# A change to a kernel

A Trainium2 kernel in Tile for eight cores. Each change is traced through the code before it is run; then its result is given, and at the end why.

## The inputs

From the reference program:

~~~python
D_MODEL = 1024
BATCH = 1
SEQ = 256
DEPTH = 1
GRID_W = 64
DA_HEADS = 4
DA_HEAD_DIM = 64
DA_V_DIM = 2 * DA_HEAD_DIM
DA_WIDTH = DA_HEADS * DA_V_DIM
Q_BLOCK = 128
ROPE_THETA = 10000.0
NA_HEADS = 8
NA_HEAD_DIM = 64
NA_WIDTH = NA_HEADS * NA_HEAD_DIM
NA_KH_MAX = 8
NA_KW = 16
N_BRANCHES = 2
IN_COLS = 3 * DA_WIDTH + 3 * NA_WIDTH + N_BRANCHES * D_MODEL
IN_SPLITS = (DA_WIDTH, 2 * DA_WIDTH, 3 * DA_WIDTH,
             3 * DA_WIDTH + NA_WIDTH, 3 * DA_WIDTH + 2 * NA_WIDTH,
             3 * DA_WIDTH + 3 * NA_WIDTH)
N_EXPERTS = 32
TOP_K = 4
D_EXPERT = 1024
SWIGLU_ALPHA = 1.702
SWIGLU_LIMIT = 7.0
MOE_BLOCK = 256
LN_EPS = 1e-5
RMS_EPS = 1e-5
DEEPNORM_ALPHA = (2 * DEPTH) ** 0.25
DEEPNORM_BETA = (8 * DEPTH) ** -0.25
kernel_name = "hybrid_diffattn_natten_moe_deepnorm"
~~~

The reference program's inputs, by name, type and shape, before any split over the cores:

~~~text
x: bfloat16 [1, 256, 1024]
w_in: bfloat16 [1, 1024, 5120]
b_in: bfloat16 [1, 5120]
lambda_q1: bfloat16 [1, 64]
lambda_k1: bfloat16 [1, 64]
lambda_q2: bfloat16 [1, 64]
lambda_k2: bfloat16 [1, 64]
subln_g: bfloat16 [1, 128]
rpb: bfloat16 [1, 8, 15, 31]
w_branch_da: bfloat16 [1, 512, 1024]
w_branch_na: bfloat16 [1, 512, 1024]
w_out: bfloat16 [1, 1024, 1024]
ln1_g: bfloat16 [1, 1024]
ln1_b: bfloat16 [1, 1024]
w_router: bfloat16 [1, 1024, 32]
b_router: bfloat16 [1, 32]
w_mlp1: bfloat16 [1, 32, 1024, 2048]
b_mlp1: bfloat16 [1, 32, 2048]
w_mlp2: bfloat16 [1, 32, 1024, 1024]
b_mlp2: bfloat16 [1, 32, 1024]
ln2_g: bfloat16 [1, 1024]
ln2_b: bfloat16 [1, 1024]
~~~

## The kernel

This version passes the check below. Parts that the changes do not touch are left out, as marked.

~~~python
import numpy as np
import concourse.bass as bass
from concourse import mybir
BF = mybir.dt.bfloat16
F32 = mybir.dt.float32
ALU = mybir.AluOpType
ACT = mybir.ActivationFunctionType
AX = mybir.AxisListType
ALL8 = ("core_a", "core_b", "hbm")
GROUPS = [list(range(8))]
ALPHA = float(2.0 ** 0.25)
LAM_INIT = 0.2
EPS = 1e-5
BIG = 512.0
def input_shard_spec():
    return {
        "rpb": (None, ALL8, None, None),
        "w_branch_da": (None, None, ALL8),
        "w_branch_na": (None, None, ALL8),
        "w_out": (None, None, ALL8),
        "w_mlp1": (None, ALL8, None, None),
        "b_mlp1": (None, ALL8, None),
        "w_mlp2": (None, ALL8, None, None),
        "b_mlp2": (None, ALL8, None),
    }
def _consts():
    import ml_dtypes
    P = 128
    ident = np.eye(P, dtype=np.float32)
# ... lines 30 to 37 left out
    pos = np.arange(256, dtype=np.float64).reshape(128, 2).T.reshape(-1)
    inv = 10000.0 ** (-np.arange(0, 64, 2, dtype=np.float64) / 64)
    ang = pos[None, :] * inv[:, None]
    cos = np.tile(np.cos(ang), (4, 1))
    sin = np.tile(np.sin(ang), (4, 1))
# ... lines 43 to 47 left out
    mask = np.concatenate([np.tile(mask[m::2].reshape(32, 32, 2).transpose(0, 2, 1).reshape(32, 64)[::-1], (4, 1)) for m in range(2)], axis=1)
    iota = np.tile(np.arange(256, dtype=np.float32)[None, :], (P, 1))
# ... lines 50 to 55 left out
    return np.concatenate(list(parts.values()), axis=1).astype(ml_dtypes.bfloat16), offs
def kernel(tc, ins, outs):
    nc = tc.nc
    out = outs[0]
    P = 128
# ... lines 61 to 67 left out
    with contextlib.ExitStack() as stack:
        cp = stack.enter_context(tc.sbuf_pool(name="cp", bufs=1))
        w1p = stack.enter_context(tc.sbuf_pool(name="w1p", bufs=18))
        w2p = stack.enter_context(tc.sbuf_pool(name="w2p", bufs=20))
        ysp = stack.enter_context(tc.sbuf_pool(name="ysp", bufs=4))
        tp = stack.enter_context(tc.sbuf_pool(name="tp", bufs=10))
        sp = stack.enter_context(tc.sbuf_pool(name="sp", bufs=2))
        psp = stack.enter_context(tc.psum_pool(name="psp", bufs=8))
        def psum(dt=F32, name="ps"):
            n = 512 if dt == F32 else 1024
            return psp.tile([P, n], dt, name=name, tag="ps")
        x_sb = cp.tile([P, 2, 1024], BF, name="x_sb", tag="tA")
        x = ins["x"]
        nc.sync.dma_start(out=x_sb[:], in_=x[0].rearrange("(p c) d -> p c d", c=2))
        const = cp.tile([P, const_np.shape[1]], BF, name="const")
        ca = offs["perm"][1]
        nc.scalar.dma_start(out=const[:, 0:ca], in_=const_dram[:, 0:ca])
        def cst(n):
            a, b = offs[n]
            return const[:, a:b]
        ident, perm, lst = cst("ident"), cst("perm"), cst("lst")
        w_in = ins["w_in"]
        wda = cp.tile([P, 8, 3, 128], BF, name="wda", tag="tB")
        wna = cp.tile([P, 8, 3, 64], BF, name="wna", tag="tE")
        wgt = cp.tile([P, 8, 2, 128], BF, name="wgt", tag="tC")
# ... lines 93 to 104 left out
        b40 = cp.tile([40, 128], BF, name="b40")
        nc.scalar.dma_start(out=b40[:], in_=b_in[0].rearrange("(h c) -> h c", c=128))
        b80 = cp.tile([80, 64], BF, name="b80")
        nc.scalar.dma_start(out=b80[:], in_=b_in[0].rearrange("(h c) -> h c", c=64))
        bv = cp.tile([P, 192], BF, name="bv")
# ... lines 110 to 113 left out
        toep = cp.tile([P, 4, 66], BF, name="toep")
# ... lines 115 to 117 left out
        lamt = cp.tile([P, 4, 64], BF, name="lamt")
        for i, n in enumerate(["lambda_q1", "lambda_q2", "lambda_k1", "lambda_k2"]):
            nc.gpsimd.dma_start(out=lamt[:, i, :], in_=bass_bcast(ins[n][0:1, :], P))
        subg = cp.tile([P, 1], BF, name="subg")
        nc.gpsimd.dma_start(out=subg[:], in_=ins["subln_g"][0, :].rearrange("(p o) -> p o", o=1))
        wbda = cp.tile([P, 4, 128], BF, name="wbda")
        nc.sync.dma_start(out=wbda[:], in_=ins["w_branch_da"][0].rearrange("(h p) c -> p h c", p=P))
        wbna = cp.tile([64, 8, 128], BF, name="wbna")
        nc.sync.dma_start(out=wbna[:], in_=ins["w_branch_na"][0].rearrange("(h p) c -> p h c", p=64))
        wo = cp.tile([P, 8, 128], BF, name="wo")
        nc.sync.dma_start(out=wo[:], in_=ins["w_out"][0].rearrange("(j p) c -> p j c", p=P))
        wr = cp.tile([P, 8, 32], BF, name="wr")
        nc.gpsimd.dma_start(out=wr[:], in_=ins["w_router"][0].rearrange("(j p) c -> p j c", p=P))
        gb = cp.tile([16, 128], BF, name="gb")
        nc.gpsimd.dma_start(out=gb[0:8, :], in_=ins["ln1_g"][0].rearrange("(j p) -> j p", p=P))
        nc.gpsimd.dma_start(out=gb[8:16, :], in_=ins["ln1_b"][0].rearrange("(j p) -> j p", p=P))
        brt = cp.tile([P, 32], BF, name="brt")
        nc.gpsimd.dma_start(out=brt[:], in_=bass_bcast(ins["b_router"][0:1, :], P))
        gbs = cp.tile([P, 2, 128], BF, name="gbs")
        for i, n in enumerate(["ln1_g", "ln1_b"]):
            nc.gpsimd.dma_start(out=gbs[:, i, :], in_=bass_bcast(ins[n][0].rearrange("(j p) -> j p", p=P)[bass.ds(pp_, 1), :], P))
        b1 = cp.tile([4, 2048], BF, name="b1")
        nc.gpsimd.dma_start(out=b1[:], in_=ins["b_mlp1"][0])
        b2 = cp.tile([4, 1024], BF, name="b2")
        nc.gpsimd.dma_start(out=b2[:], in_=ins["b_mlp2"][0])
        g2 = cp.tile([P, 2, 256], BF, name="g2")
        for i, n in enumerate(["ln2_g", "ln2_b"]):
            src = bass.AP(tensor=ins[n][0:1, 0:1].tensor, offset=0, ap=[[0, 32], [256, 4], [1, 256]])
            nc.gpsimd.dma_start(out=g2[:, i, :], in_=src)
        W1, W2 = ins["w_mlp1"], ins["w_mlp2"]
        w1t, w2t = {}, {}
        flow = []
        def stream(dst, src, size):
            d = nc.sync.dma_start(out=dst, in_=src)
            flow.append((d, size))
            back, i = size, len(flow) - 2
            while i >= 0 and back + flow[i][1] <= 6:
                back += flow[i][1]
                i -= 1
            if i >= 0:
                tc.add_manual_dep(d.ins, flow[i][0].ins.name, mybir.DependencyInfo(mybir.DependencyClass.Sync, mybir.DependencyReason.DATA), reason="bounded queue")
        for e in range(4):
            for j in range(8):
                t = w1p.tile([P, 2048], BF, name="w1t", tag="w1t")
                stream(t[:], W1[0, e, j * P:(j + 1) * P, :], 2)
                w1t[e, j] = t
            for m in range(8):
                t = w2p.tile([P, 1024], BF, name="w2t", tag="w2t")
                stream(t[:], W2[0, e, m * P:(m + 1) * P, :], 1)
                w2t[e, m] = t
        ones = cp.tile([P, 128], BF, name="ones")
        nc.vector.memset(ones[:], 1.0)
        nhalf = cp.tile([P, 2], F32, name="nhalf")
        nc.vector.memset(nhalf[:], -0.5)
        bdf = cp.tile([P, 128], F32, name="bdf")
        nc.gpsimd.tensor_copy(bdf[:], cst("bd"))
        oneh = cp.tile([4, 4, 256], BF, name="oneh")
        nc.vector.memset(oneh[:], 1.0)
        nc.vector.tensor_tensor(out=oneh[:], in0=oneh[:], in1=ident[0:4, 0:4].unsqueeze(2).to_broadcast([4, 4, 256]), op=ALU.mult)
        bias_na = cp.tile([P, 2, 256], BF, name="bias_na")
# ... lines 178 to 187 left out
        ball = cp.tile([P, 40], F32, name="ball")
        nc.vector.tensor_copy(ball[:], pbt[:, 0:40])
        ball64 = cp.tile([64, 80], F32, name="ball64")
        nc.vector.tensor_copy(ball64[:], pbt[0:64, 64:144])
        bcol = cp.tile([P, 6], F32, name="bcol")
# ... lines 193 to 199 left out
        lprod = tp.tile([P, 2, 64], F32, name="lprod", tag="t1k")
        nc.vector.tensor_tensor(out=lprod[:], in0=lamt[:, 0:2, :], in1=lamt[:, 2:4, :], op=ALU.mult)
        lsum = cp.tile([P, 2], F32, name="lsum")
        nc.vector.tensor_reduce(out=lsum[:], in_=lprod[:], axis=AX.X, op=ALU.add)
        lexp = cp.tile([P, 2], F32, name="lexp")
        nc.scalar.activation(lexp[:], lsum[:], ACT.Exp)
        neglam = cp.tile([P, 1], F32, name="neglam")
        nc.vector.scalar_tensor_tensor(out=neglam[:], in0=lexp[:, 1:2], scalar=-LAM_INIT, in1=lexp[:, 0:1], op0=ALU.add, op1=ALU.subtract)
        sg02 = cp.tile([P, 1], F32, name="sg02")
        nc.vector.tensor_scalar(out=sg02[:], in0=subg[:], scalar1=1.0 - LAM_INIT, scalar2=None, op0=ALU.mult)
        xT = cp.tile([P, 8, 256], BF, name="xT", tag="tD")
# ... lines 211 to 217 left out
        xs = cp.tile([P, 256], F32, name="xs")
# ... lines 219 to 223 left out
        qk = tp.tile([P, 2, 256], BF, name="qk", tag="t1k")
# ... lines 225 to 232 left out
        v_sb = cp.tile([P, 2, 192], BF, name="v_sb")
# ... lines 234 to 238 left out
        qn = cp.tile([64, 2, 256], BF, name="qn")
# ... lines 240 to 243 left out
        t1 = tp.tile([P, 2, 256], BF, name="t1", tag="t1k")
        nc.vector.tensor_tensor(out=t1[:], in0=qk[:], in1=cst("cos").unsqueeze(1).to_broadcast([P, 2, 256]), op=ALU.mult)
        t2 = tp.tile([P, 2, 256], BF, name="t2", tag="t1k")
        nc.vector.tensor_tensor(out=t2[:], in0=psr[:].rearrange("p (s t) -> p s t", s=2), in1=cst("sin").unsqueeze(1).to_broadcast([P, 2, 256]), op=ALU.mult)
        kr = tp.tile([P, 256], BF, name="kr", tag="t1k")
        nc.vector.tensor_tensor(out=kr[:], in0=t1[:, 1, :], in1=t2[:, 1, :], op=ALU.add)
        qr = tp.tile([P, 128], BF, name="qr", tag="t1k")
# ... lines 251 to 253 left out
        mx = cp.tile([P, 2], F32, name="mx")
        nmx = cp.tile([P, 2], F32, name="nmx")
        sums = cp.tile([P, 2], F32, name="sums")
        pp = tp.tile([P, 2, 256], BF, name="pp", tag="t1k")
# ... lines 258 to 262 left out
        rs = cp.tile([P, 2], F32, name="rs")
        nc.vector.reciprocal(rs[:], sums[:])
        rl = cp.tile([P, 1], F32, name="rl")
        nc.vector.tensor_tensor(out=rl[:], in0=rs[:, 1:2], in1=neglam[:], op=ALU.mult)
        wa = tp.tile([P, 256], BF, name="wa", tag="t1k")
        nc.vector.tensor_scalar(out=wa[:], in0=pp[:, 0, :], scalar1=rs[:, 0:1], scalar2=None, op0=ALU.mult)
        ww = tp.tile([P, 256], BF, name="ww", tag="t1k")
# ... lines 270 to 273 left out
        wT = tp.tile([P, 2, 128], BF, name="wT", tag="t1k")
# ... lines 275 to 278 left out
        sq = tp.tile([P, 128], F32, name="sq", tag="t1k")
        ssq = cp.tile([P, 1], F32, name="ssq")
        nc.scalar.activation(sq[:], pso[:, 0:128], ACT.Square, accum_out=ssq[:])
        msq = cp.tile([P, 1], F32, name="msq")
        nc.vector.tensor_scalar(out=msq[:], in0=ssq[:], scalar1=1.0 / 128, scalar2=EPS, op0=ALU.mult, op1=ALU.add)
        rr = cp.tile([P, 1], F32, name="rr")
        nc.gpsimd.tensor_tensor(out=rr[:], in0=msq[:], in1=nhalf[:, 0:1], op=ALU.pow)
        oa = tp.tile([P, 128], BF, name="oa", tag="t1k")
        nc.vector.tensor_scalar(out=oa[:], in0=pso[:, 0:128], scalar1=rr[:], scalar2=None, op0=ALU.mult)
        pat = psum(BF, "pat")
        nc.tensor.transpose(pat[:, 0:128], oa[:], ident)
        aT = cp.tile([P, 128], BF, name="aT")
        nc.vector.tensor_scalar(out=aT[:], in0=pat[:, 0:128], scalar1=sg02[:], scalar2=None, op0=ALU.mult)
        aall = cp.tile([P, 8, 128], BF, name="aall")
        with tc.collective(replica_groups=GROUPS, shared_outs=[aall[:]], sems=1) as cc:
            inc = cc.remote_dma_broadcast_einops(aall[:], aT[:], remote_sem=cc.sems[0], repeat="R p f -> S p R f")
            cc.wait_inc(cc.sems[0], inc, acquire=[aall[:]])
        ns = psum(name="ns")
        nmax = cp.tile([P, 2], F32, name="nmax")
        nneg = cp.tile([P, 2], F32, name="nneg")
        nsum = cp.tile([P, 2], F32, name="nsum")
        pn = tp.tile([P, 2, 256], BF, name="pn", tag="t1k")
# ... lines 301 to 308 left out
        nrec = cp.tile([P, 2], F32, name="nrec")
        nc.vector.reciprocal(nrec[:], nsum[:])
        pnn = tp.tile([P, 2, 256], BF, name="pnn", tag="t1k")
# ... lines 312 to 317 left out
        pT = tp.tile([P, 2, 256], BF, name="pT", tag="t1k")
        nc.vector.tensor_copy(pT[:].rearrange("p k q -> p (k q)"), pnt[:, 0:512])
        psnb = psum(name="psnb")
        for k in range(2):
            nc.tensor.matmul(psnb[0:64, 0:256], v_sb[:, k, 128:192], pT[:, k, :], start=(k == 0), stop=(k == 1))
        nbT = tp.tile([64, 256], BF, name="nbT", tag="t1k")
        nc.scalar.copy(nbT[:], psnb[0:64, 0:256])
        nball = cp.tile([64, 8, 256], BF, name="nball", tag="tA")
        with tc.collective(replica_groups=GROUPS, shared_outs=[nball[:]], sems=1) as cc:
            inc = cc.remote_dma_broadcast_einops(nball[:], nbT[:], remote_sem=cc.sems[0], repeat="R p f -> S p R f")
            cc.wait_inc(cc.sems[0], inc, acquire=[nball[:]])
        psg = psum(name="psg")
        for s in range(2):
            for j in range(8):
                nc.tensor.matmul(psg[:, s * 256:(s + 1) * 256], wgt[:, j, s, :], xT[:, j, :], start=(j == 0), stop=(j == 7))
        bgh = cp.tile([P, 2], F32, name="bgh")
        nc.vector.tensor_scalar(out=bgh[:], in0=bcol[:, 4:6], scalar1=0.5, scalar2=None, op0=ALU.mult)
        gth = cp.tile([P, 2, 256], F32, name="gth")
        for s in range(2):
# ... lines 337 to 339 left out
        gbc = cp.tile([P, 2, 8], F32, name="gbc")
        nc.vector.tensor_copy(gbc[:].rearrange("p a j -> p (a j)"), pgb[:, 0:16])
        gw = cp.tile([P, 8, 2, 32], BF, name="gw")
# ... lines 343 to 347 left out
        cgb = cp.tile([P, 2, 32], F32, name="cgb")
        nc.vector.tensor_copy(cgb[:, 0, :], pcg[:, 0:32])
        nc.vector.tensor_tensor(out=cgb[:, 1, :], in0=pcg[:, 32:64], in1=brt[:], op=ALU.add)
        gws = cp.tile([P, 32], F32, name="gws")
# ... lines 352 to 357 left out
        ma = tp.tile([P, 256], F32, name="ma", tag="t1k")
        nc.vector.scalar_tensor_tensor(out=ma[:], in0=gth[:, 0, :], scalar=1.0, in1=psy[:, 0:256], op0=ALU.add, op1=ALU.mult)
        mb_ = tp.tile([P, 256], F32, name="mb_", tag="t1k")
        nc.vector.scalar_tensor_tensor(out=mb_[:], in0=gth[:, 1, :], scalar=1.0, in1=psy[:, 256:512], op0=ALU.add, op1=ALU.mult)
        mg = tp.tile([P, 256], BF, name="mg", tag="t1k")
        nc.vector.tensor_tensor(out=mg[:], in0=ma[:], in1=mb_[:], op=ALU.add)
        mall = cp.tile([P, 8, 256], BF, name="mall", tag="tB")
        with tc.collective(replica_groups=GROUPS, shared_outs=[mall[:]], sems=1) as cc:
            inc = cc.remote_dma_broadcast_einops(mall[:], mg[:], remote_sem=cc.sems[0], repeat="R p f -> S p R f")
            cc.wait_inc(cc.sems[0], inc, acquire=[mall[:]])
        psz = psum(name="psz")
        for j in range(8):
            nc.tensor.matmul(psz[:, 0:256], wo[:, j, :], mall[:, j, :], start=(j == 0), stop=(j == 7))
        zT = tp.tile([P, 256], F32, name="zT", tag="t1k")
        nc.vector.scalar_tensor_tensor(out=zT[:], in0=psz[:, 0:256], scalar=0.5, in1=xs[:], op0=ALU.mult, op1=ALU.add)
        zTb = tp.tile([P, 256], BF, name="zTb", tag="t1k")
        nc.scalar.copy(zTb[:], zT[:])
        psl = psum(name="psl")
        for c in range(2):
            nc.tensor.matmul(psl[:, c * 32:(c + 1) * 32], zT[:, c * P:(c + 1) * P], gws[:], start=True, stop=True)
        pzt = psum(BF, "pzt")
        for c in range(2):
            nc.tensor.transpose(pzt[:, c * 128:(c + 1) * 128], zTb[:, c * P:(c + 1) * P], ident)
        zb = cp.tile([P, 2, 128], BF, name="zb")
        nc.scalar.copy(zb[:].rearrange("p c k -> p (c k)"), pzt[:, 0:256])
        stl = cp.tile([P, 2, 38], F32, name="stl")
        nc.vector.tensor_copy(stl[:, :, 0:32], psl[:, 0:64].rearrange("p (c k) -> p c k", c=2))
        for c in range(2):
            nc.vector.bn_stats(out=stl[:, c, 32:38], in_=pzt[:, c * 128:(c + 1) * 128])
        stall = cp.tile([P, 8, 76], F32, name="stall", tag="tE")
        with tc.collective(replica_groups=GROUPS, shared_outs=[stall[:]], sems=1) as cc:
            inc = cc.remote_dma_broadcast_einops(stall[:], stl[:].rearrange("p c k -> p (c k)"), remote_sem=cc.sems[0], repeat="R p f -> S p R f")
            cc.wait_inc(cc.sems[0], inc, acquire=[stall[:]])
        zall = cp.tile([P, 8, 256], BF, name="zall", tag="tA")
        with tc.collective(replica_groups=GROUPS, shared_outs=[zall[:]], sems=1) as cc:
            inc = cc.remote_dma_broadcast_einops(zall[:], zb[:].rearrange("p c k -> p (c k)"), remote_sem=cc.sems[0], repeat="R p f -> S p R f")
            cc.wait_inc(cc.sems[0], inc, acquire=[zall[:]])
        lraw = tp.tile([P, 2, 32], F32, name="lraw", tag="t1k")
        nc.vector.tensor_reduce(out=lraw[:], in_=stall[:].rearrange("p r (c k) -> p c k r", c=2)[:, :, 0:32, :], axis=AX.X, op=ALU.add)
        mv = cp.tile([P, 2, 2], F32, name="mv")
        st6 = tp.tile([P, 2, 48], F32, name="st6", tag="t1k")
        nc.vector.tensor_copy(st6[:].rearrange("p c (r k) -> p c r k", k=6), stall[:].rearrange("p r (c k) -> p c r k", c=2)[:, :, :, 32:38])
        for c in range(2):
            nc.vector.bn_aggr(out=mv[:, c, :], in_=st6[:, c, :])
        vare = cp.tile([P, 2], F32, name="vare")
        nc.vector.tensor_scalar(out=vare[:], in0=mv[:, :, 1], scalar1=EPS, scalar2=None, op0=ALU.add)
        rstd = cp.tile([P, 2], F32, name="rstd")
        nc.gpsimd.tensor_tensor(out=rstd[:], in0=vare[:], in1=nhalf[:], op=ALU.pow)
        nmu = cp.tile([P, 2], F32, name="nmu")
        nc.vector.tensor_scalar(out=nmu[:], in0=mv[:, :, 0], scalar1=-1.0, scalar2=None, op0=ALU.mult)
        lg = tp.tile([P, 2, 32], F32, name="lg", tag="t1k")
        for c in range(2):
            nc.vector.scalar_tensor_tensor(out=lg[:, c, :], in0=cgb[:, 0, :], scalar=nmu[:, c:c + 1], in1=lraw[:, c, :], op0=ALU.mult, op1=ALU.add)
        lg2 = tp.tile([P, 2, 32], F32, name="lg2", tag="t1k")
        top8 = cp.tile([P, 2, 8], F32, name="top8")
        msk = cp.tile([P, 2, 32], BF, name="msk")
# ... lines 414 to 417 left out
        mk4 = cp.tile([P, 2, 4], BF, name="mk4")
        nc.vector.tensor_copy(mk4[:], msk[:, :, bass.ds(pv_ * 4, 4)])
        nm4 = cp.tile([P, 2, 4], BF, name="nm4")
        nc.vector.tensor_scalar(out=nm4[:], in0=mk4[:], scalar1=-BIG, scalar2=BIG, op0=ALU.mult, op1=ALU.add)
        ppos = psum(name="ppos")
        nc.tensor.matmul(ppos[:, 0:8], lst, mk4[:].rearrange("p c e -> p (c e)"), start=True, stop=False)
        nc.tensor.matmul(ppos[:, 4:8], ones[:], mk4[:, 0, :], start=False, stop=False)
        nc.tensor.matmul(ppos[:, 0:8], ident, nm4[:].rearrange("p c e -> p (c e)"), start=False, stop=True)
        ntop = cp.tile([P, 2], F32, name="ntop")
        nc.vector.tensor_scalar(out=ntop[:], in0=top8[:, :, 0], scalar1=-1.0, scalar2=None, op0=ALU.mult)
        ex = tp.tile([P, 2, 32], F32, name="ex", tag="t1k")
        gu = tp.tile([P, 2, 32], F32, name="gu", tag="t1k")
        gsum = cp.tile([P, 2], F32, name="gsum")
# ... lines 431 to 433 left out
        grec = cp.tile([P, 2], F32, name="grec")
        nc.vector.reciprocal(grec[:], gsum[:])
        gt4 = cp.tile([P, 2, 4], BF, name="gt4")
        for c in range(2):
            nc.vector.tensor_scalar(out=gt4[:, c, :], in0=gu[:, c, bass.ds(pv_ * 4, 4)], scalar1=grec[:, c:c + 1], scalar2=None, op0=ALU.mult)
        xh = cp.tile([P, 2, 8, 128], BF, name="xh", tag="tC")
        for c in range(2):
            nc.vector.tensor_scalar(out=xh[:, c], in0=zall[:].rearrange("p r (c k) -> p c r k", c=2)[:, c], scalar1=nmu[:, c:c + 1], scalar2=rstd[:, c:c + 1], op0=ALU.add, op1=ALU.mult)
        xres = cp.tile([P, 2, 1024], BF, name="xres", tag="tD")
        nc.gpsimd.memset(xres[:], 0.0)
        gbsA = cp.tile([P, 2, 128], F32, name="gbsA")
        nc.vector.tensor_scalar(out=gbsA[:], in0=gbs[:], scalar1=ALPHA, scalar2=None, op0=ALU.mult)
        xsl = tp.tile([P, 2, 128], F32, name="xsl", tag="t1k")
        for c in range(2):
            nc.vector.tensor_scalar(out=xsl[:, c, :], in0=zb[:, c, :], scalar1=nmu[:, c:c + 1], scalar2=rstd[:, c:c + 1], op0=ALU.add, op1=ALU.mult)
        xs2 = tp.tile([P, 2, 128], F32, name="xs2", tag="t1k")
# ... lines 450 to 452 left out
        for c in range(2):
            nc.tensor.transpose(pg4[0:4, c * 128:(c + 1) * 128], gt4[:, c, :], ident)
        g4T = cp.tile([4, 256], BF, name="g4T")
        nc.scalar.copy(g4T[:], pg4[0:4, 0:256])
        part = cp.tile([P, 2, 1024], BF, name="part")
        def moe(C):
            nblk = 4 * C // 128
            S = cp.tile([P, 2, 4, C], BF, name="S")
            nc.vector.tensor_tensor(
                out=S[:].rearrange("p c e s -> p (c e) s"),
                in0=cst("iota")[:, 0:C].unsqueeze(1).to_broadcast([P, 8, C]),
                in1=ppos[:, 0:8].unsqueeze(2).to_broadcast([P, 8, C]),
                op=ALU.is_equal,
            )
            xg = cp.tile([P, 8, 4 * C], BF, name="xg", tag="tB")
            per = 512 // (4 * C) if 4 * C <= 512 else 1
            for j in range(8):
                for n0 in range(0, 4 * C, 512):
                    nn = min(512, 4 * C)
                    if per == 1 or j % per == 0:
                        pxg = psum(name="pxg")
                    o = (j % per) * nn
                    for c in range(2):
                        nc.tensor.matmul(pxg[:, o:o + nn], xh[:, c, j, :], S[:, c].rearrange("p e s -> p (e s)")[:, n0:n0 + nn], start=(c == 0), stop=(c == 1))
                    dst = xg[:, j, n0:n0 + nn]
                    if j % 2 == 0:
                        nc.vector.tensor_scalar(out=dst, in0=pxg[:, o:o + nn], scalar1=gbc[:, 0, j:j + 1], scalar2=gbc[:, 1, j:j + 1], op0=ALU.mult, op1=ALU.add)
                    else:
                        nc.scalar.activation(dst, pxg[:, o:o + nn], ACT.Identity, bias=gbc[:, 1, j:j + 1], scale=gbc[:, 0, j:j + 1])
            SG = cp.tile([P, 2, 4, C], BF, name="SG")
            nc.vector.tensor_tensor(
                out=SG[:].rearrange("p c e s -> p (c e) s"),
                in0=S[:].rearrange("p c e s -> p (c e) s"),
                in1=gt4[:].rearrange("p c e -> p (c e)").unsqueeze(2).to_broadcast([P, 8, C]),
                op=ALU.mult,
            )
            SGT = cp.tile([P, nblk, 256], BF, name="SGT")
            for b in range(nblk):
                psg_ = psum(BF, "psg_")
                for c in range(2):
                    nc.tensor.transpose(psg_[:, c * 128:(c + 1) * 128], SG[:, c].rearrange("p e s -> p (e s)")[:, b * 128:(b + 1) * 128], ident)
                nc.scalar.copy(SGT[:, b, :], psg_[:, 0:256])
            pouts = {}
            def out_start():
                for c in range(2):
                    for hf in range(2):
                        po = psum(name="po")
                        pouts[c, hf] = po
                        nc.tensor.matmul(po[:], ident, xres[:, c, hf * 512:(hf + 1) * 512], start=True, stop=False)
                        nc.tensor.matmul(po[:], g4T[:, c * 128:(c + 1) * 128], b2[:, hf * 512:(hf + 1) * 512], start=False, stop=False)
            def out_add(e, last):
                for hf in range(2):
                    for c in range(2):
                        nc.tensor.matmul(pouts[c, hf][:], SGT[:, e, c * 128:(c + 1) * 128], ysb[e][:, hf * 512:(hf + 1) * 512], start=False, stop=last)
            ysb = {}
            for e in range(4):
                actT = sp.tile([P, 8, C], BF, name="actT", tag="actT")
                hp = [psum(name="hp") for _ in range(4)]
                for j in range(-1, 8):
                    for m in range(8):
                        for gl in range(2):
                            o = ((m % 2) * 2 + gl) * C
                            dst = hp[m // 2][:, o:o + C]
                            if j < 0:
                                lhs = b1[:].rearrange("e (i t) -> e t i", t=2)[:, gl, m * 128:(m + 1) * 128]
                                nc.tensor.matmul(dst, lhs, oneh[:, e, 0:C], start=(m % 2 == 0 and gl == 0), stop=False)
                            else:
                                lhs = w1t[e, j][:].rearrange("p (i t) -> p t i", t=2)[:, gl, m * 128:(m + 1) * 128]
                                nc.tensor.matmul(dst, lhs, xg[:, j, e * C:(e + 1) * C], start=False, stop=(j == 7 and m % 2 == 1 and gl == 1))
                for b in range(4):
                    hv = hp[b][:].rearrange("p (m g s) -> p g m s", m=2, g=2)
                    gl = sp.tile([P, 2, C], BF, name="gl", tag="gl")
                    nc.vector.tensor_scalar(out=gl[:], in0=hv[:, 0], scalar1=7.0, scalar2=None, op0=ALU.min)
                    th = sp.tile([P, 2, C], BF, name="th", tag="th")
                    nc.scalar.activation(th[:], gl[:], ACT.Tanh, scale=0.851)
                    ln = sp.tile([P, 2, C], BF, name="ln", tag="ln")
                    nc.vector.tensor_scalar(out=ln[:], in0=hv[:, 1], scalar1=7.0, scalar2=-7.0, op0=ALU.min, op1=ALU.max)
                    tt = sp.tile([P, 2, C], BF, name="tt", tag="tt")
                    nc.vector.scalar_tensor_tensor(out=tt[:], in0=th[:], scalar=1.0, in1=gl[:], op0=ALU.add, op1=ALU.mult)
                    nc.vector.scalar_tensor_tensor(out=actT[:, 2 * b:2 * b + 2, :], in0=ln[:], scalar=1.0, in1=tt[:], op0=ALU.add, op1=ALU.mult)
                yb = [psum(name="yb") for _ in range(2)]
                for m in range(8):
                    for hf in range(2):
                        nc.tensor.matmul(yb[hf][:], actT[:, m, :], w2t[e, m][:, hf * 512:(hf + 1) * 512], start=(m == 0), stop=(m == 7))
                ysb[e] = ysp.tile([P, 1024], BF, name="ysb", tag="ysb")
                nc.scalar.mul(ysb[e][:, 0:512], yb[0][:], 0.5)
                nc.vector.tensor_scalar(out=ysb[e][:, 512:1024], in0=yb[1][:], scalar1=0.5, scalar2=None, op0=ALU.mult)
                if e == 2:
                    out_start()
                    for i in range(3):
                        out_add(i, False)
            out_add(3, True)
            for hf in range(2):
                nc.scalar.copy(part[:, 0, hf * 512:(hf + 1) * 512], pouts[0, hf][:])
                nc.vector.tensor_copy(part[:, 1, hf * 512:(hf + 1) * 512], pouts[1, hf][:])
        moe(128)
        yr = cp.tile([P, 8, 256], BF, name="yr", tag="tC")
        with tc.collective(replica_groups=GROUPS, shared_outs=[yr[:]], sems=1) as cc:
            inc = cc.remote_dma_broadcast_einops(
                yr[:], part[:], remote_sem=cc.sems[0],
                rearrange="R (S a) c (q f) -> S (a c q) R f", sizes=dict(a=16, q=4))
            cc.wait_inc(cc.sems[0], inc, acquire=[yr[:]])
        py = psum(name="py")
        for r in range(8):
            nc.tensor.matmul(py[:, 0:256], ident, yr[:, r, :], start=(r == 0), stop=(r == 7))
        stt = cp.tile([P, 2], F32, name="stt")
        sqd = tp.tile([P, 256], F32, name="sqd", tag="t1k")
# ... lines 560 to 563 left out
        mv2 = cp.tile([P, 2], F32, name="mv2")
        nc.vector.tensor_copy(mv2[:], pst[:, 0:2])
        nvar = cp.tile([P, 1], F32, name="nvar")
        nc.vector.scalar_tensor_tensor(out=nvar[:], in0=mv2[:, 0:1], scalar=mv2[:, 0:1], in1=mv2[:, 1:2], op0=ALU.mult, op1=ALU.subtract)
        ve2 = cp.tile([P, 1], F32, name="ve2")
        nc.vector.tensor_scalar(out=ve2[:], in0=nvar[:], scalar1=-1.0, scalar2=EPS, op0=ALU.mult, op1=ALU.add)
        rs2 = cp.tile([P, 1], F32, name="rs2")
        nc.gpsimd.tensor_tensor(out=rs2[:], in0=ve2[:], in1=nhalf[:, 0:1], op=ALU.pow)
        o1 = tp.tile([P, 256], F32, name="o1", tag="t1k")
        nc.vector.tensor_scalar(out=o1[:], in0=py[:, 0:256], scalar1=mv2[:, 0:1], scalar2=rs2[:], op0=ALU.subtract, op1=ALU.mult)
        o2 = tp.tile([P, 256], F32, name="o2", tag="t1k")
        nc.vector.tensor_tensor(out=o2[:], in0=o1[:], in1=g2[:, 0, :], op=ALU.mult)
        o3 = tp.tile([P, 256], BF, name="o3", tag="t1k")
        nc.vector.tensor_tensor(out=o3[:], in0=o2[:], in1=g2[:, 1, :], op=ALU.add)
        oall = cp.tile([P, 8, 256], BF, name="oall", tag="tD")
        with tc.collective(replica_groups=GROUPS, shared_outs=[oall[:]], sems=1) as cc:
            inc = cc.remote_dma_broadcast_einops(oall[:], o3[:], remote_sem=cc.sems[0], repeat="R p f -> S p R f")
            cc.wait_inc(cc.sems[0], inc, acquire=[oall[:]])
        ov = out[0].rearrange("(r t) (q f) -> (t q) r f", r=8, q=4)
        nc.sync.dma_start(out=ov, in_=oall[:])
def bass_bcast(ap, n):
    return ap.to_broadcast([n, ap.shape[1]])
~~~

## The check

Each version is built for the chip and then run in the instruction-level simulator with its race detector on. The run must end, and the outputs must be finite and agree with the reference within bounds. A version can fail by a data race, a semaphore race, a deadlock, NaN or inf, wrong values, a read of memory that it has not written, or a refusal by the build. The simulator fills memory that was never written with NaN and refuses most reads of bytes that still belong to an earlier tile. Tile gives a tile its slot at its first write; tiles of one tag take their slots in the order in which the code first writes them, while other ready work may be reordered; a deadlock over slots is found when the kernel is built.

## Change 1, to the kernel above

~~~diff
--- before.py
+++ after.py
@@ -67,9 +67,9 @@
     import contextlib
     with contextlib.ExitStack() as stack:
         cp = stack.enter_context(tc.sbuf_pool(name="cp", bufs=1))
-        w1p = stack.enter_context(tc.sbuf_pool(name="w1p", bufs=18))
-        w2p = stack.enter_context(tc.sbuf_pool(name="w2p", bufs=20))
-        ysp = stack.enter_context(tc.sbuf_pool(name="ysp", bufs=4))
+        w1p = stack.enter_context(tc.sbuf_pool(name="w1p", bufs=1))
+        w2p = stack.enter_context(tc.sbuf_pool(name="w2p", bufs=1))
+        ap_ = stack.enter_context(tc.sbuf_pool(name="ap", bufs=1))
         tp = stack.enter_context(tc.sbuf_pool(name="tp", bufs=10))
         sp = stack.enter_context(tc.sbuf_pool(name="sp", bufs=2))
         psp = stack.enter_context(tc.psum_pool(name="psp", bufs=8))
@@ -145,10 +145,25 @@
             src = bass.AP(tensor=ins[n][0:1, 0:1].tensor, offset=0, ap=[[0, 32], [256, 4], [1, 256]])
             nc.gpsimd.dma_start(out=g2[:, i, :], in_=src)
         W1, W2 = ins["w_mlp1"], ins["w_mlp2"]
-        w1t, w2t = {}, {}
+        NW1, NW2 = 19, 16
+        w1b = [w1p.tile([P, 2048], BF, name=f"w1b{i}") for i in range(NW1)]
+        w2b = [w2p.tile([P, 1024], BF, name=f"w2b{i}") for i in range(NW2)]
+        order = []
+        for e in range(4):
+            order += [(1, e, j) for j in range(8)] + [(2, e, m) for m in range(8)]
+        early = sum(1 for k, e, j in order if e < 2) + NW1 - 16
+        def w1t(e, j):
+            return w1b[(e * 8 + j) % NW1]
+        def w2t(e, m):
+            return w2b[(e * 8 + m) % NW2]
+        def load(k, e, j):
+            if k == 1:
+                return nc.sync.dma_start(out=w1t(e, j)[:], in_=W1[0, e, j * P:(j + 1) * P, :])
+            return nc.sync.dma_start(out=w2t(e, j)[:], in_=W2[0, e, j * P:(j + 1) * P, :])
         flow = []
-        def stream(dst, src, size):
-            d = nc.sync.dma_start(out=dst, in_=src)
+        for k, e, j in order[:early]:
+            d = load(k, e, j)
+            size = 2 if k == 1 else 1
             flow.append((d, size))
             back, i = size, len(flow) - 2
             while i >= 0 and back + flow[i][1] <= 6:
@@ -156,15 +171,6 @@
                 i -= 1
             if i >= 0:
                 tc.add_manual_dep(d.ins, flow[i][0].ins.name, mybir.DependencyInfo(mybir.DependencyClass.Sync, mybir.DependencyReason.DATA), reason="bounded queue")
-        for e in range(4):
-            for j in range(8):
-                t = w1p.tile([P, 2048], BF, name="w1t", tag="w1t")
-                stream(t[:], W1[0, e, j * P:(j + 1) * P, :], 2)
-                w1t[e, j] = t
-            for m in range(8):
-                t = w2p.tile([P, 1024], BF, name="w2t", tag="w2t")
-                stream(t[:], W2[0, e, m * P:(m + 1) * P, :], 1)
-                w2t[e, m] = t
         ones = cp.tile([P, 128], BF, name="ones")
         nc.vector.memset(ones[:], 1.0)
         nhalf = cp.tile([P, 2], F32, name="nhalf")
@@ -290,9 +296,6 @@
         aT = cp.tile([P, 128], BF, name="aT")
         nc.vector.tensor_scalar(out=aT[:], in0=pat[:, 0:128], scalar1=sg02[:], scalar2=None, op0=ALU.mult)
         aall = cp.tile([P, 8, 128], BF, name="aall")
-        with tc.collective(replica_groups=GROUPS, shared_outs=[aall[:]], sems=1) as cc:
-            inc = cc.remote_dma_broadcast_einops(aall[:], aT[:], remote_sem=cc.sems[0], repeat="R p f -> S p R f")
-            cc.wait_inc(cc.sems[0], inc, acquire=[aall[:]])
         ns = psum(name="ns")
         nmax = cp.tile([P, 2], F32, name="nmax")
         nneg = cp.tile([P, 2], F32, name="nneg")
@@ -323,9 +326,11 @@
         nbT = tp.tile([64, 256], BF, name="nbT", tag="t1k")
         nc.scalar.copy(nbT[:], psnb[0:64, 0:256])
         nball = cp.tile([64, 8, 256], BF, name="nball", tag="tA")
-        with tc.collective(replica_groups=GROUPS, shared_outs=[nball[:]], sems=1) as cc:
-            inc = cc.remote_dma_broadcast_einops(nball[:], nbT[:], remote_sem=cc.sems[0], repeat="R p f -> S p R f")
-            cc.wait_inc(cc.sems[0], inc, acquire=[nball[:]])
+        with tc.collective(replica_groups=GROUPS, shared_outs=[aall[:], nball[:]], sems=2) as cc:
+            inc1 = cc.remote_dma_broadcast_einops(aall[:], aT[:], remote_sem=cc.sems[0], repeat="R p f -> S p R f")
+            inc2 = cc.remote_dma_broadcast_einops(nball[:], nbT[:], remote_sem=cc.sems[1], repeat="R p f -> S p R f")
+            cc.wait_inc(cc.sems[0], inc1, acquire=[aall[:]])
+            cc.wait_inc(cc.sems[1], inc2, acquire=[nball[:]])
         psg = psum(name="psg")
         for s in range(2):
             for j in range(8):
@@ -378,25 +383,24 @@
         pzt = psum(BF, "pzt")
         for c in range(2):
             nc.tensor.transpose(pzt[:, c * 128:(c + 1) * 128], zTb[:, c * P:(c + 1) * P], ident)
-        zb = cp.tile([P, 2, 128], BF, name="zb")
-        nc.scalar.copy(zb[:].rearrange("p c k -> p (c k)"), pzt[:, 0:256])
-        stl = cp.tile([P, 2, 38], F32, name="stl")
+        msgc = cp.tile([P, 408], BF, name="msgc")
+        zb = msgc[:, 0:256].rearrange("p (c k) -> p c k", c=2)
+        stl = msgc[:, 256:408].bitcast(F32).rearrange("p (c k) -> p c k", c=2)
+        nc.scalar.copy(msgc[:, 0:256], pzt[:, 0:256])
         nc.vector.tensor_copy(stl[:, :, 0:32], psl[:, 0:64].rearrange("p (c k) -> p c k", c=2))
         for c in range(2):
             nc.vector.bn_stats(out=stl[:, c, 32:38], in_=pzt[:, c * 128:(c + 1) * 128])
-        stall = cp.tile([P, 8, 76], F32, name="stall", tag="tE")
-        with tc.collective(replica_groups=GROUPS, shared_outs=[stall[:]], sems=1) as cc:
-            inc = cc.remote_dma_broadcast_einops(stall[:], stl[:].rearrange("p c k -> p (c k)"), remote_sem=cc.sems[0], repeat="R p f -> S p R f")
-            cc.wait_inc(cc.sems[0], inc, acquire=[stall[:]])
-        zall = cp.tile([P, 8, 256], BF, name="zall", tag="tA")
-        with tc.collective(replica_groups=GROUPS, shared_outs=[zall[:]], sems=1) as cc:
-            inc = cc.remote_dma_broadcast_einops(zall[:], zb[:].rearrange("p c k -> p (c k)"), remote_sem=cc.sems[0], repeat="R p f -> S p R f")
-            cc.wait_inc(cc.sems[0], inc, acquire=[zall[:]])
+        call = cp.tile([P, 8, 408], BF, name="call", tag="tA")
+        with tc.collective(replica_groups=GROUPS, shared_outs=[call[:]], sems=1) as cc:
+            inc = cc.remote_dma_broadcast_einops(call[:], msgc[:], remote_sem=cc.sems[0], repeat="R p f -> S p R f")
+            cc.wait_inc(cc.sems[0], inc, acquire=[call[:]])
+        zall = call[:, :, 0:256]
+        stall = call[:].bitcast(F32)[:, :, 128:204]
         lraw = tp.tile([P, 2, 32], F32, name="lraw", tag="t1k")
-        nc.vector.tensor_reduce(out=lraw[:], in_=stall[:].rearrange("p r (c k) -> p c k r", c=2)[:, :, 0:32, :], axis=AX.X, op=ALU.add)
+        nc.vector.tensor_reduce(out=lraw[:], in_=stall.rearrange("p r (c k) -> p c k r", c=2)[:, :, 0:32, :], axis=AX.X, op=ALU.add)
         mv = cp.tile([P, 2, 2], F32, name="mv")
         st6 = tp.tile([P, 2, 48], F32, name="st6", tag="t1k")
-        nc.vector.tensor_copy(st6[:].rearrange("p c (r k) -> p c r k", k=6), stall[:].rearrange("p r (c k) -> p c r k", c=2)[:, :, :, 32:38])
+        nc.vector.tensor_copy(st6[:].rearrange("p c (r k) -> p c r k", k=6), stall.rearrange("p r (c k) -> p c r k", c=2)[:, :, :, 32:38])
         for c in range(2):
             nc.vector.bn_aggr(out=mv[:, c, :], in_=st6[:, c, :])
         vare = cp.tile([P, 2], F32, name="vare")
@@ -422,7 +426,16 @@
         ppos = psum(name="ppos")
         nc.tensor.matmul(ppos[:, 0:8], lst, mk4[:].rearrange("p c e -> p (c e)"), start=True, stop=False)
         nc.tensor.matmul(ppos[:, 4:8], ones[:], mk4[:, 0, :], start=False, stop=False)
+        for c in range(2):
+            nc.tensor.matmul(ppos[:, 8:12], ones[:], mk4[:, c, :], start=False, stop=False)
         nc.tensor.matmul(ppos[:, 0:8], ident, nm4[:].rearrange("p c e -> p (c e)"), start=False, stop=True)
+        cnt = cp.tile([P, 2], F32, name="cnt")
+        nc.vector.tensor_reduce(out=cnt[0:1, 0:1], in_=ppos[0:1, 8:12], axis=AX.X, op=ALU.max)
+        nc.vector.tensor_scalar(out=cnt[0:1, 1:2], in0=cnt[0:1, 0:1], scalar1=64.5, scalar2=None, op0=ALU.is_gt)
+        flag = cp.tile([1, 1], mybir.dt.int32, name="flag")
+        nc.vector.scalar_tensor_tensor(out=flag[:], in0=cnt[0:1, 0:1], scalar=128.5, in1=cnt[0:1, 1:2], op0=ALU.is_gt, op1=ALU.add)
+        pos = cp.tile([P, 8], F32, name="pos")
+        nc.vector.tensor_copy(pos[:], ppos[:, 0:8])
         ntop = cp.tile([P, 2], F32, name="ntop")
         nc.vector.tensor_scalar(out=ntop[:], in0=top8[:, :, 0], scalar1=-1.0, scalar2=None, op0=ALU.mult)
         ex = tp.tile([P, 2, 32], F32, name="ex", tag="t1k")
@@ -438,7 +451,7 @@
             nc.vector.tensor_scalar(out=gt4[:, c, :], in0=gu[:, c, bass.ds(pv_ * 4, 4)], scalar1=grec[:, c:c + 1], scalar2=None, op0=ALU.mult)
         xh = cp.tile([P, 2, 8, 128], BF, name="xh", tag="tC")
         for c in range(2):
-            nc.vector.tensor_scalar(out=xh[:, c], in0=zall[:].rearrange("p r (c k) -> p c r k", c=2)[:, c], scalar1=nmu[:, c:c + 1], scalar2=rstd[:, c:c + 1], op0=ALU.add, op1=ALU.mult)
+            nc.vector.tensor_scalar(out=xh[:, c], in0=zall.rearrange("p r (c k) -> p c r k", c=2)[:, c], scalar1=nmu[:, c:c + 1], scalar2=rstd[:, c:c + 1], op0=ALU.add, op1=ALU.mult)
         xres = cp.tile([P, 2, 1024], BF, name="xres", tag="tD")
         nc.gpsimd.memset(xres[:], 0.0)
         gbsA = cp.tile([P, 2, 128], F32, name="gbsA")
@@ -455,97 +468,135 @@
         g4T = cp.tile([4, 256], BF, name="g4T")
         nc.scalar.copy(g4T[:], pg4[0:4, 0:256])
         part = cp.tile([P, 2, 1024], BF, name="part")
-        def moe(C):
+        def moe(C, base, loads):
             nblk = 4 * C // 128
-            S = cp.tile([P, 2, 4, C], BF, name="S")
+            per = 128 // C
+            for l in loads:
+                load(*l)
+            S = ap_.tile([P, 2, 4, C], BF, name="S", tag="S")
+            if base:
+                pb = cp.tile([P, 8], F32, name="pb")
+                nc.vector.tensor_scalar(out=pb[:], in0=pos[:], scalar1=-float(base), scalar2=None, op0=ALU.add)
+            else:
+                pb = pos
             nc.vector.tensor_tensor(
                 out=S[:].rearrange("p c e s -> p (c e) s"),
                 in0=cst("iota")[:, 0:C].unsqueeze(1).to_broadcast([P, 8, C]),
-                in1=ppos[:, 0:8].unsqueeze(2).to_broadcast([P, 8, C]),
+                in1=pb[:].unsqueeze(2).to_broadcast([P, 8, C]),
                 op=ALU.is_equal,
             )
             xg = cp.tile([P, 8, 4 * C], BF, name="xg", tag="tB")
-            per = 512 // (4 * C) if 4 * C <= 512 else 1
+            jb = 512 // (4 * C)
             for j in range(8):
-                for n0 in range(0, 4 * C, 512):
-                    nn = min(512, 4 * C)
-                    if per == 1 or j % per == 0:
-                        pxg = psum(name="pxg")
-                    o = (j % per) * nn
+                if j % jb == 0:
+                    pxg = psum(name="pxg")
+                o = (j % jb) * 4 * C
+                for c in range(2):
+                    nc.tensor.matmul(pxg[:, o:o + 4 * C], xh[:, c, j, :], S[:, c].rearrange("p e s -> p (e s)"), start=(c == 0), stop=(c == 1))
+                dst = xg[:, j, :]
+                if j % 2 == 0:
+                    nc.vector.tensor_scalar(out=dst, in0=pxg[:, o:o + 4 * C], scalar1=gbc[:, 0, j:j + 1], scalar2=gbc[:, 1, j:j + 1], op0=ALU.mult, op1=ALU.add)
+                else:
+                    nc.scalar.activation(dst, pxg[:, o:o + 4 * C], ACT.Identity, bias=gbc[:, 1, j:j + 1], scale=gbc[:, 0, j:j + 1])
+            SG = ap_.tile([P, 2, 4, C], BF, name="SG", tag="SG")
+            SGT = ap_.tile([P, nblk, 256], BF, name="SGT", tag="SGT")
+            def gated():
+                nc.vector.tensor_tensor(
+                    out=SG[:].rearrange("p c e s -> p (c e) s"),
+                    in0=S[:].rearrange("p c e s -> p (c e) s"),
+                    in1=gt4[:].rearrange("p c e -> p (c e)").unsqueeze(2).to_broadcast([P, 8, C]),
+                    op=ALU.mult,
+                )
+                for b in range(nblk):
+                    psg_ = psum(BF, "psg_")
                     for c in range(2):
-                        nc.tensor.matmul(pxg[:, o:o + nn], xh[:, c, j, :], S[:, c].rearrange("p e s -> p (e s)")[:, n0:n0 + nn], start=(c == 0), stop=(c == 1))
-                    dst = xg[:, j, n0:n0 + nn]
-                    if j % 2 == 0:
-                        nc.vector.tensor_scalar(out=dst, in0=pxg[:, o:o + nn], scalar1=gbc[:, 0, j:j + 1], scalar2=gbc[:, 1, j:j + 1], op0=ALU.mult, op1=ALU.add)
-                    else:
-                        nc.scalar.activation(dst, pxg[:, o:o + nn], ACT.Identity, bias=gbc[:, 1, j:j + 1], scale=gbc[:, 0, j:j + 1])
-            SG = cp.tile([P, 2, 4, C], BF, name="SG")
-            nc.vector.tensor_tensor(
-                out=SG[:].rearrange("p c e s -> p (c e) s"),
-                in0=S[:].rearrange("p c e s -> p (c e) s"),
-                in1=gt4[:].rearrange("p c e -> p (c e)").unsqueeze(2).to_broadcast([P, 8, C]),
-                op=ALU.mult,
-            )
-            SGT = cp.tile([P, nblk, 256], BF, name="SGT")
-            for b in range(nblk):
-                psg_ = psum(BF, "psg_")
-                for c in range(2):
-                    nc.tensor.transpose(psg_[:, c * 128:(c + 1) * 128], SG[:, c].rearrange("p e s -> p (e s)")[:, b * 128:(b + 1) * 128], ident)
-                nc.scalar.copy(SGT[:, b, :], psg_[:, 0:256])
+                        nc.tensor.transpose(psg_[:, c * 128:(c + 1) * 128], SG[:, c].rearrange("p e s -> p (e s)")[:, b * 128:(b + 1) * 128], ident)
+                    nc.scalar.copy(SGT[:, b, :], psg_[:, 0:256])
             pouts = {}
             def out_start():
-                for c in range(2):
-                    for hf in range(2):
+                for hf in range(2):
+                    for c in range(2):
                         po = psum(name="po")
                         pouts[c, hf] = po
-                        nc.tensor.matmul(po[:], ident, xres[:, c, hf * 512:(hf + 1) * 512], start=True, stop=False)
-                        nc.tensor.matmul(po[:], g4T[:, c * 128:(c + 1) * 128], b2[:, hf * 512:(hf + 1) * 512], start=False, stop=False)
-            def out_add(e, last):
+                        src = part if base else xres
+                        nc.tensor.matmul(po[:], ident, src[:, c, hf * 512:(hf + 1) * 512], start=True, stop=False)
+                        if not base:
+                            nc.tensor.matmul(po[:], g4T[:, c * 128:(c + 1) * 128], b2[:, hf * 512:(hf + 1) * 512], start=False, stop=False)
+            def out_add(blk, last):
                 for hf in range(2):
                     for c in range(2):
-                        nc.tensor.matmul(pouts[c, hf][:], SGT[:, e, c * 128:(c + 1) * 128], ysb[e][:, hf * 512:(hf + 1) * 512], start=False, stop=last)
-            ysb = {}
-            for e in range(4):
-                actT = sp.tile([P, 8, C], BF, name="actT", tag="actT")
-                hp = [psum(name="hp") for _ in range(4)]
+                        nc.tensor.matmul(pouts[c, hf][:], SGT[:, blk, c * 128:(c + 1) * 128], ysb[:, blk, hf * 512:(hf + 1) * 512], start=False, stop=last)
+            ysb = ap_.tile([P, nblk, 1024], BF, name="ysb", tag="ysb")
+            mb = 512 // (2 * C)
+            nb = 8 // mb
+            actT = {}
+            def mlp1(e):
+                actT[e] = sp.tile([P, 8, C], BF, name="actT", tag="actT")
+                hp = [psum(name="hp") for _ in range(nb)]
                 for j in range(-1, 8):
                     for m in range(8):
                         for gl in range(2):
-                            o = ((m % 2) * 2 + gl) * C
-                            dst = hp[m // 2][:, o:o + C]
+                            o = ((m % mb) * 2 + gl) * C
+                            dst = hp[m // mb][:, o:o + C]
                             if j < 0:
                                 lhs = b1[:].rearrange("e (i t) -> e t i", t=2)[:, gl, m * 128:(m + 1) * 128]
-                                nc.tensor.matmul(dst, lhs, oneh[:, e, 0:C], start=(m % 2 == 0 and gl == 0), stop=False)
+                                nc.tensor.matmul(dst, lhs, oneh[:, e, 0:C], start=(m % mb == 0 and gl == 0), stop=False)
                             else:
-                                lhs = w1t[e, j][:].rearrange("p (i t) -> p t i", t=2)[:, gl, m * 128:(m + 1) * 128]
-                                nc.tensor.matmul(dst, lhs, xg[:, j, e * C:(e + 1) * C], start=False, stop=(j == 7 and m % 2 == 1 and gl == 1))
-                for b in range(4):
-                    hv = hp[b][:].rearrange("p (m g s) -> p g m s", m=2, g=2)
-                    gl = sp.tile([P, 2, C], BF, name="gl", tag="gl")
+                                lhs = w1t(e, j)[:].rearrange("p (i t) -> p t i", t=2)[:, gl, m * 128:(m + 1) * 128]
+                                nc.tensor.matmul(dst, lhs, xg[:, j, e * C:(e + 1) * C], start=False, stop=(j == 7 and m % mb == mb - 1 and gl == 1))
+                for b in range(nb):
+                    hv = hp[b][:].rearrange("p (m g s) -> p g m s", m=mb, g=2)
+                    gl = sp.tile([P, mb, C], BF, name="gl", tag="gl")
                     nc.vector.tensor_scalar(out=gl[:], in0=hv[:, 0], scalar1=7.0, scalar2=None, op0=ALU.min)
-                    th = sp.tile([P, 2, C], BF, name="th", tag="th")
+                    th = sp.tile([P, mb, C], BF, name="th", tag="th")
                     nc.scalar.activation(th[:], gl[:], ACT.Tanh, scale=0.851)
-                    ln = sp.tile([P, 2, C], BF, name="ln", tag="ln")
+                    ln = sp.tile([P, mb, C], BF, name="ln", tag="ln")
                     nc.vector.tensor_scalar(out=ln[:], in0=hv[:, 1], scalar1=7.0, scalar2=-7.0, op0=ALU.min, op1=ALU.max)
-                    tt = sp.tile([P, 2, C], BF, name="tt", tag="tt")
+                    tt = sp.tile([P, mb, C], BF, name="tt", tag="tt")
                     nc.vector.scalar_tensor_tensor(out=tt[:], in0=th[:], scalar=1.0, in1=gl[:], op0=ALU.add, op1=ALU.mult)
-                    nc.vector.scalar_tensor_tensor(out=actT[:, 2 * b:2 * b + 2, :], in0=ln[:], scalar=1.0, in1=tt[:], op0=ALU.add, op1=ALU.mult)
+                    nc.vector.scalar_tensor_tensor(out=actT[e][:, mb * b:mb * (b + 1), :], in0=ln[:], scalar=1.0, in1=tt[:], op0=ALU.add, op1=ALU.mult)
+            def mlp2(e):
+                p0, blk = (e % per) * C, e // per
                 yb = [psum(name="yb") for _ in range(2)]
                 for m in range(8):
                     for hf in range(2):
-                        nc.tensor.matmul(yb[hf][:], actT[:, m, :], w2t[e, m][:, hf * 512:(hf + 1) * 512], start=(m == 0), stop=(m == 7))
-                ysb[e] = ysp.tile([P, 1024], BF, name="ysb", tag="ysb")
-                nc.scalar.mul(ysb[e][:, 0:512], yb[0][:], 0.5)
-                nc.vector.tensor_scalar(out=ysb[e][:, 512:1024], in0=yb[1][:], scalar1=0.5, scalar2=None, op0=ALU.mult)
-                if e == 2:
-                    out_start()
-                    for i in range(3):
-                        out_add(i, False)
-            out_add(3, True)
+                        nc.tensor.matmul(yb[hf][p0:p0 + C, :], actT[e][:, m, :], w2t(e, m)[:, hf * 512:(hf + 1) * 512], start=(m == 0), stop=(m == 7))
+                nc.scalar.mul(ysb[p0:p0 + C, blk, 0:512], yb[0][p0:p0 + C, :], 0.5)
+                nc.vector.tensor_scalar(out=ysb[p0:p0 + C, blk, 512:1024], in0=yb[1][p0:p0 + C, :], scalar1=0.5, scalar2=None, op0=ALU.mult)
+            mlp1(0)
+            gated()
+            mlp1(1)
+            mlp2(0)
+            mlp1(2)
+            mlp2(1)
+            out_start()
+            if C == 64:
+                out_add(0, False)
+                mlp1(3)
+                mlp2(2)
+                mlp2(3)
+                out_add(1, True)
+            else:
+                out_add(0, False)
+                out_add(1, False)
+                mlp2(2)
+                out_add(2, False)
+                mlp1(3)
+                mlp2(3)
+                out_add(3, True)
             for hf in range(2):
                 nc.scalar.copy(part[:, 0, hf * 512:(hf + 1) * 512], pouts[0, hf][:])
                 nc.vector.tensor_copy(part[:, 1, hf * 512:(hf + 1) * 512], pouts[1, hf][:])
-        moe(128)
+        late = order[early:]
+        which = nc.values_load(flag[0:1, 0:1], min_val=0, max_val=2)
+        for arm in tc.Switch(which, 3):
+            if arm == 0:
+                moe(64, 0, late)
+            elif arm == 1:
+                moe(128, 0, late)
+            else:
+                moe(128, 0, late)
+                moe(128, 128, order)
         yr = cp.tile([P, 8, 256], BF, name="yr", tag="tC")
         with tc.collective(replica_groups=GROUPS, shared_outs=[yr[:]], sems=1) as cc:
             inc = cc.remote_dma_broadcast_einops(
~~~

### Trace

1. The hunks, in order.
- Pools: `w1p` and `w2p` go to `bufs=1`, `ysp` goes, `ap_` (`bufs=1`) comes.
- Weights: 19 named `w1b` tiles and 16 `w2b` tiles, indexed modulo `NW1` and `NW2`. `order` has 64 entries, `early` are loaded ahead, and the loop over experts is removed.
- The `aall` collective moves into the `nball` one, with `sems=2`.
- `zb` and `stl` become views of `msgc`. `zall` and `stall` become views of `call` (tag `tA`), sent by one collective.
- `ppos` gains columns 8:12; `cnt`, `flag` and `pos` are new.
- `xh` reads the `zall` view.
- `moe(C, base, loads)` is rewritten with `mlp1`, `gated`, `mlp2` and loads at its top. `tc.Switch` on `flag` picks one of three arms.

2. Pools and space. Weights were 18*4096 + 20*2048 = 114688 bytes per partition and are now 19*4096 + 16*2048 = 110592. `ysb` (8192), `S`, `SG` and `SGT` (2048 each at C=128) move to `ap_` with the same total. Tag `tA` grows from 4096 to 8*408*2 = 6528. `pos`, `cnt`, `flag` and `pb` are small. The net change is about -1.6 KiB plus small tiles, so no growth matters here.

3. Early loads. Entries with e < 2 number 32, so `early` = 32 + 19 - 16 = 35. `order[:35]` covers W1 indices 0..15 and 16..18, and W2 indices 0..15. These fill `w1b0..w1b18` and `w2b0..w2b15` once each, with no overwrite. The back-dependency loop walks `flow` as before. Up to this point `w1b0` holds expert 0, j=0.

4. Merged first collective. Question: is `aall` read before its new wait? Its producer `aT` precedes. The printed lines between the old and new place are `ns` through `nbT`, which touch `v_sb`, `pT` and `psnb`; lines 301 to 308 and 312 to 317 are left out. Each output has its own semaphore (`sems[0]` with `inc1`, `sems[1]` with `inc2`), so neither wait can be met by the other transfer. The printed lines give no fault.

5. `msgc` and `call`. `msgc[:, 256:408]` is 152 bf16, or 76 floats starting at byte 512, a multiple of 4. Viewed as `c k`, k = 38: 32 logits plus 6 statistics. Columns 0:32 and 32:38 are written for both c, and 0:256 by the scalar copy, so all 408 columns are written before the send. On arrival, 408 bf16 make 204 floats, and 128:204 is the same 76. The strides agree, and `zall` is 0:256. Later uses `zb[:, c, :]` index a view, which works as before. Closed.

6. `ppos` columns 8:12. The first matmul has `start=True`, which by the Trainium skill's PSUM page clears the written bits of the whole 2 KiB bank. The first matmul into 8:12 therefore overwrites and the second adds. With `ones` as the stationary operand, each partition receives the count over 256 tokens. `cnt[0:1, 0:1]` is written by the reduce, and `cnt[0:1, 1:2]` by the comparison with 64.5. `flag` = (count > 128.5) + (count > 64.5), which is 0, 1 or 2. Only partition 0 is read, and it is written. `pos` copies 0:8 after the last matmul into them.

7. Loads inside `moe`. The deciding lines are
`for l in loads: load(*l)`
at the top of `moe`, before `S`, `xg` and every `mlp1`. In arms 0 and 1 `loads` is `late = order[35:]`.
- First trip: `(1, 2, 3)`. `w1t(2, 3)` is `w1b[(16 + 3) % 19]` = `w1b[0]`. The DMA writes expert 2, j=3 there.
- Fifth trip: `(1, 2, 7)`, index 23, slot 4.
- Then `(2, 2, 0..7)`: W2 index 16..23, slots 0..7.
- Then `(1, 3, 0..7)`: index 24..31, slots 5..12.
- Last: `(2, 3, 7)`: index 31, slot 15.

Question: have the old contents of these slots been consumed by then? The readers of `w1b0` are in `mlp1`: `lhs = w1t(e, j)[:]...`. `mlp1(0)` is called further down, after the whole load loop, and nothing before `moe` reads any `w1b` or `w2b`. So the old contents have no reader before the overwrite.

8. What order is enforced? These are fixed tiles, written again rather than allocated anew, so no slot release separates the versions. Tile derives dependences from access history in the order the code issues them. The late DMA into `w1b0` is after the early DMA (write after write), and `mlp1(0)`'s matmul is after the late DMA (read after write). The read is thus ordered, with no race and no cycle, and it is ordered to see the late data.

By hand: `mlp1(0)`, j=0 reads `w1b[0]`, now W1 index 19 (expert 2, j=3) where expert 0, j=0 is needed. j=4 reads slot 4, index 23 (expert 2, j=7). j=7 reads slot 7, index 26 (expert 3, j=2). `mlp1(1)`, j=0..4 read slots 8..12, indices 27..31 (expert 3), while j=5..7 (slots 13..15) are still right. `mlp2(0)` reads `w2b0..7`, now expert 2's, and `mlp2(1)` reads `w2b8..15`, now expert 3's. Experts 2 and 3 are right: `w1t(2, 0..2)` are slots 16..18, untouched, and the rest hold the late data.

9. Arm 2, as a check. Its first `moe` has the same fault. Its second has `loads = order`, all 64: slot 0 gets index 0 and then index 19, again before any reader. The fault is in every arm, whichever way `flag` falls on a core.

10. Size of the effect. Two of four local experts on each of eight cores, so 16 of 32 experts, use another expert's matrices. The routed weights `gt4` multiply those results into `part`, which is summed across cores and normalised. The matrices are real input weights, fully loaded, so the values stay finite; the clamps at 7.0 bound the activations too.

11. Remaining parts of `moe`. PSUM at C=128: four `po` stay live from `out_start`; `mlp2(2)` takes two and releases them, then `mlp1(3)` takes four `hp`, giving 8 of 8. `mlp2(3)` needs two, which the `hp` release gives, since their evacuation depends only on `mlp1(3)`. At C=64, `nb` = 2, so there are fewer. `actT` has two slots: `mlp1(2)` follows `mlp2(0)`, and `mlp1(3)` follows `mlp2(1)`. No cycle.

12. C=64 layout. `mb` = 4; offsets run to (3*2+1)*64 + 64 = 512, one bank. `p0` is 0 or 64, a quadrant start, and each expert has its own `yb` tiles. `blk` = e // 2 matches the `(e s)` columns that `SGT` transposes: 128 columns hold two experts. `out_add(0)` follows `mlp2(0)` and `mlp2(1)`; `out_add(1)` follows `mlp2(2)` and `mlp2(3)`. All of `ysb` is written before it is read.

13. Weighing. No printed line gives a build refusal, an unwritten read or an unordered pair. The late loads overwriting slots 0..12 of `w1b` and all of `w2b` before experts 0 and 1 use them is certain on every schedule, because the recorded order demands it. The forecast is that the run ends with finite outputs that disagree with the reference. What remains uncertain is the builder's handling of `tc.Switch` and `nc.values_load`, on which the Trainium skill says nothing.

Verdict before the run: it gives wrong values (chance of passing: 3 in 100).

### Result

The version produced NaN or inf.

~~~text
concourse.bass_interp.WorkerFailure: Worker process crashed during simulation: 1 (exit code 1), 2 (exit code 1), 3 (exit code 1), 4 (exit code 1), 5 (exit code 1), 6 (exit code 1), 7 (exit code 1), 8 (exit code 1)
Worker 1 raised bass_rust.NonfiniteError: msgc_565 has 32 nan elements, 0.061274509803921566%
(The other workers' errors are in this exception's `raised`, and on stderr.)
~~~

## Trying a fix

Worker 1 reports 32 NaN elements in `msgc`: 32 of 128*408 = 52224, the printed 0.0613%. `msgc` is declared BF, but `stl` stores 76 F32 values per partition in it. Read as bf16, their low halves are arbitrary bits: 9728 halves, about one in 256 with an all-ones exponent, predict about 38 NaN patterns. The broadcast of `msgc[:]` reads them so. The change's BF declaration set it off; `call` repeats it. Both tiles need F32 storage with bf16 views for `zb` and `zall`; finite bf16 pairs make finite F32 words. Step 7's second fault, hidden behind this one, also needs mending: each late load must follow its slot's last reader. Hence 5 loads after `mlp1(0)`, 16 after `mlp2(0)`, 8 after `mlp2(1)`; the second pass of arm 2 first loads 35.

~~~diff
--- before.py
+++ after.py
@@ -384,17 +384,18 @@
         for c in range(2):
             nc.tensor.transpose(pzt[:, c * 128:(c + 1) * 128], zTb[:, c * P:(c + 1) * P], ident)
-        msgc = cp.tile([P, 408], BF, name="msgc")
-        zb = msgc[:, 0:256].rearrange("p (c k) -> p c k", c=2)
-        stl = msgc[:, 256:408].bitcast(F32).rearrange("p (c k) -> p c k", c=2)
-        nc.scalar.copy(msgc[:, 0:256], pzt[:, 0:256])
+        msgc = cp.tile([P, 204], F32, name="msgc")
+        zflat = msgc[:, 0:128].bitcast(BF)
+        zb = zflat.rearrange("p (c k) -> p c k", c=2)
+        stl = msgc[:, 128:204].rearrange("p (c k) -> p c k", c=2)
+        nc.scalar.copy(zflat, pzt[:, 0:256])
         nc.vector.tensor_copy(stl[:, :, 0:32], psl[:, 0:64].rearrange("p (c k) -> p c k", c=2))
         for c in range(2):
             nc.vector.bn_stats(out=stl[:, c, 32:38], in_=pzt[:, c * 128:(c + 1) * 128])
-        call = cp.tile([P, 8, 408], BF, name="call", tag="tA")
+        call = cp.tile([P, 8, 204], F32, name="call", tag="tA")
         with tc.collective(replica_groups=GROUPS, shared_outs=[call[:]], sems=1) as cc:
             inc = cc.remote_dma_broadcast_einops(call[:], msgc[:], remote_sem=cc.sems[0], repeat="R p f -> S p R f")
             cc.wait_inc(cc.sems[0], inc, acquire=[call[:]])
-        zall = call[:, :, 0:256]
-        stall = call[:].bitcast(F32)[:, :, 128:204]
+        zall = call[:].bitcast(BF)[:, :, 0:256]
+        stall = call[:, :, 128:204]
         lraw = tp.tile([P, 2, 32], F32, name="lraw", tag="t1k")
         nc.vector.tensor_reduce(out=lraw[:], in_=stall.rearrange("p r (c k) -> p c k r", c=2)[:, :, 0:32, :], axis=AX.X, op=ALU.add)
@@ -472,6 +473,9 @@
             nblk = 4 * C // 128
             per = 128 // C
-            for l in loads:
-                load(*l)
+            pending = iter(loads)
+            def feed(n):
+                for _ in range(n):
+                    load(*next(pending))
+            feed(len(loads) - (len(order) - early))
             S = ap_.tile([P, 2, 4, C], BF, name="S", tag="S")
             if base:
@@ -565,9 +569,12 @@
                 nc.vector.tensor_scalar(out=ysb[p0:p0 + C, blk, 512:1024], in0=yb[1][p0:p0 + C, :], scalar1=0.5, scalar2=None, op0=ALU.mult)
             mlp1(0)
+            feed(5)
             gated()
             mlp1(1)
             mlp2(0)
+            feed(16)
             mlp1(2)
             mlp2(1)
+            feed(8)
             out_start()
             if C == 64:
~~~

The message keeps its 816 bytes per partition, but its read as F32 meets only finite words. The 29 late loads split as 5 + 16 + 8 in their old order; each comes after the reader of its slot's old contents and before the reader of the new. Every one waits only on earlier work, so no cycle is added. Risks are the `bitcast` from F32 to BF and a further fault in the switch arms, which the NaN kept from running. Chance of passing: 80 in 100.

The patched version passed the check.

The pass confirms the finiteness reading and shows the whole patch agreeing with the reference; the patched version was not run on a chip. The `F32` declarations only quiet the check, since the bytes sent are the same. The `feed` calls cure the weight fault; no run tested either part alone. The message names no instruction, but "The broadcast of `msgc[:]` reads them so" fits the code: no other printed line reads those bytes of `msgc` as bf16.

## Why change 1 failed

The simulator judged the finiteness of `msgc` in bf16, the dtype of the view through which it was read: the message's percentage is taken over 128*408 elements. The broadcast reads `msgc[:]` without a bitcast, so its view has the tile's declared dtype; the view's dtype is what decides. Before the change `stl` and `stall` were `F32` tiles and `zb` and `zall` BF ones.

The second fault has its own rule: a fixed tile written again keeps program order, so a reader placed after the overwrite gets the new data. Before the change each weight had a newly allocated tile, whose slot waited for its old readers.

The send is bf16 to bf16 and the statistics are read through an fp32 view, so no arithmetic sees the halves as bf16. On a chip this first failure harms nothing; only the checker objects.

The trace in hindsight. Step 5 went wrong. It checked strides and coverage, "all 408 columns are written before the send", and ended "Closed". It assumed that a view's bytes are as harmless under the tile's own dtype as under the view's. The printed `BF` in the tile line beside `.bitcast(F32)`, with a check that fails on NaN, would have raised the question; multiplying the count of low halves by about 1/258 forecasts dozens of NaN patterns.

Step 13's "the run ends with finite outputs" falls with it. Steps 7 to 10 name another fault, early overwriting of `w1b` and `w2b`. It lies later in the code and the failing run did not reach it, so its wrong values were never seen in a run. The patched version mends it together with the dtypes and passed, which agrees with those steps but does not prove them alone. The counts in steps 2, 3 and 7 recount correctly.

To carry over. When a change packs fp32 data into a tile declared bf16 through a bitcast, ask what the low halves look like in the dtype of each view that reads them, because this simulator's finiteness check goes by that dtype, which is the declared one where the read has no bitcast. Declaring the mixed tile fp32 and viewing the finite bf16 part avoids the false NaN. A fault that the trace has found further down still needs its own repair, since the first failure can hide it.
